# A change to a kernel

A Trainium2 kernel in raw Bass. Each change is traced through the code before it is run; then its result is given, and at the end why.

## The inputs

From the reference program:

~~~python
D_MODEL = 1024
BATCH = 1
SEQ = 512
DEPTH = 1
D_INNER = 2 * D_MODEL
D_ATTN = D_INNER // 2
D_SSM = D_INNER - D_ATTN
SB_HEAD_DIM = 64
SB_HEADS = D_ATTN // SB_HEAD_DIM
SSM_HEAD_DIM = 64
SSM_HEADS = D_SSM // SSM_HEAD_DIM
SSM_GROUPS = 2
SSM_STATE = 128
CONV_WIDTH = 4
SSD_CHUNK = 128
Q_BLOCK = 128
NORM_EPS = 1e-6
D_XBC = D_SSM + 2 * SSM_GROUPS * SSM_STATE
D_PROJ = 4 * D_ATTN + D_XBC + SSM_HEADS + D_SSM
DT_MIN = 1e-3
DT_MAX = 1e-1
DEPTH_2 = 2
N_MIXERS = 2
RWKV_HEAD = 64
RWKV_HEADS = D_MODEL // RWKV_HEAD
DECAY_LORA = 64
AAA_LORA = 64
MV_LORA = 32
GATE_LORA = 160
GN_EPS = 64e-5
N_RWKV_BRANCHES = 6
ATT_HEADS = 16
QK_HEAD = 64
V_HEAD = 64
Q_LORA = 256
KV_LORA = 128
IDX_HEADS = 8
IDX_DIM = 64
TOPK_MAX = 256
DSA_IN = Q_LORA + KV_LORA + IDX_DIM + IDX_HEADS
REL_BUCKETS = 32
REL_MAX_DIST = 128
D_FF = 2816
CONV_W = 3
DN_ALPHA = (2 * DEPTH_2) ** 0.25
DN_BETA = (8 * DEPTH_2) ** -0.25
LN_EPS = 1e-5
_drawn_inputs = setup_inputs
def setup_inputs(seed=0):
    out = dict(first_inputs(seed))
    for name, value in second_inputs(seed + 1).items():
        if name != "x":
            out[name + "_2"] = value
    return out
def setup_inputs(seed=0):
    import zlib
    import numpy as np
    out = dict(_drawn_inputs(seed))
    spreads = {}
    factors = {'conv_b': 6.389,
     'd_skip': 3.56,
     'rwkv_w1_2': 4.648,
     'rwkv_w2_2': 4.692,
     'rwkv_a0_2': 5.624,
     'rwkv_k_k_2': 8.0,
     'rwkv_k_a_2': 4.902,
     'rwkv_lnx_g_2': 8.0,
     'rwkv_lnx_b_2': 8.0,
     'dsa_q_norm_g_2': 8.0,
     'dsa_kv_norm_g_2': 8.0,
     'dsa_kidx_g_2': 8.0,
     'dsa_kidx_b_2': 8.0,
     'ffn_conv_b_2': 6.081}
    for name, (base, spread) in spreads.items():
        noise = np.random.default_rng([zlib.crc32(name.encode()), seed]).standard_normal(out[name].shape)
        drawn = base * np.exp(spread * noise) if base else spread * noise
        out[name] = jnp.asarray(drawn.astype(out[name].dtype))
    for name, factor in factors.items():
        out[name] = (out[name] * factor).astype(out[name].dtype)
    return out
~~~

## The kernel

This version passes the check below. Parts that the changes do not touch are left out, as marked.

~~~python
import numpy as np
import concourse.bass as bass
from concourse import mybir
from contextlib import ExitStack
P = 128
T = 512
D = 1024
KT = D // P
NB = T // P
HD = 64
H = D // HD
D_SSM = 1024
# ... lines 13 to 27 left out
SB_N = 1280
# ... lines 29 to 33 left out
COL_AT = {}
_n = 0
for _name, _w in COLS:
    COL_AT[_name] = _n
    _n += _w
N_COLS = _n
MATS = ["ident", "ones", "head_ones", "lt", "le", "gt", "neg_ge", "neg_ones", "flip", "neg_after", "lt_le64", "first64", "pairs64_0",
        "pairs64_1", "pairs64_2", "ident64"]
MAT_AT = {m: i for i, m in enumerate(MATS)}
# ... lines 43 to 55 left out
    return np.concatenate([np.asarray(out[m], np.float32) for m in MATS], axis=1)
# ... lines 57 to 75 left out
def program(nc, A, out, stop=None, dump=None):
# ... lines 77 to 85 left out
    def sem(name):
        section.append(nc.alloc_semaphore(name))
        return section[-1]
# ... lines 89 to 92 left out
    with ctx:
        F = [sb(f"act{i}", [P, KT, T]) for i in range(5)]
        ring = sb("weight_ring", [P, RING, CHUNK])
        cols = sb("cols", [P, N_COLS])
        squares = sb("squares", [P, len(MATS) * P])
        small = sb("small", [P, 256])
        mod = sb("mod", [P, 24])
        stat = sb("stat", [P, 2, T])
# ... lines 101 to 117 left out
        PS = ctx.enter_context(nc.psum_tensor("banks", [P, 8, T], f32))
        late = sb("late", [P, SB_N])
        aux = sb("aux", [P, 3584])
        ctx.callback(give_up, 0)
        restore("first")
        def col(name, i):
            return cols[:, COL_AT[name] + i:COL_AT[name] + i + 1]
        def mat(name):
            return squares[:, MAT_AT[name] * P:MAT_AT[name] * P + P]
        def mat4(name):
            return mat(name).unsqueeze(1).to_broadcast([P, 4, P])
        plan = []
        def planned(array, n_tiles, k_tiles, n_cols=P):
            for n in n_tiles:
# ... lines 132 to 141 stand in the diff
        planned(A["w_out"], range(16), 8)
        planned(A["w_rkv"], range(24), 8)
        planned(A["w_w1"], range(1), 8, 64)
        planned(A["w_a1"], range(1), 8, 64)
        planned(A["w_g1"], range(2), 8, 80)
        planned(A["w_o"], range(8), 8)
        planned(A["up0"], [i + j * FT for i in range(FT) for j in range(2)], 8)
        planned(A["down0"], range(FT), 8)
        planned(A["d_in"], range(4), 8)
        planned(A["d_widx"], range(1), 8, 8)
        planned(A["d_uq"], range(8), 2)
        planned(A["d_qidx"], range(4), 2)
        planned(A["d_wo"], range(8), 8)
# ... lines 155 to 157 left out
        weight_used = nc.alloc_semaphore("weight_used")
        stored = nc.alloc_semaphore("out_stored")
        at = {"issued": 0, "used": 0, "ahead": 0}
        def next_chunk(pe):
            i = at["used"]
            pe.wait_ge(weight_loaded[i % RING], 16 * (i // RING + 1))
            at["used"] += 1
            at["ahead"] = max(0, at["ahead"] - 1)
            return ring[:, i % RING, :]
# ... lines 167 to 169 left out
                def _(pe):
                    for p in programs:
                        p["tensor"](pe)
                @block.vector
                def _(dve):
                    for p in programs:
                        p["vector"](dve)
                @block.scalar
                def _(act):
                    for p in programs:
                        p["scalar"](act)
                @block.sync
                def _(sp):
                    stream(sp)
        def gemm_program(name, n_tiles, k_tiles, rhs, evac, n_cols=P, prepare=None, rhs_ready=None):
            per = -(-k_tiles // 8)
            first = at["used"] + at["ahead"]
            at["ahead"] += per * n_tiles
            names = list(evac)
            taken = {e: sem(name + "_taken_by_" + e) for e in names}
            who = lambda n: names[n % len(names)]
            nth = lambda n: n // len(names) + 1
            prepared = sem(name + "_prepared") if prepare else None
            def tensor(pe):
                for n in range(n_tiles):
                    if n >= 4:
                        pe.wait_ge(taken[who(n - 4)], nth(n - 4))
                    for k in range(k_tiles):
# ... lines 198 to 205 left out
                        if k % 8 == 7 or k == k_tiles - 1:
                            mm.then_inc(weight_used, 1)
            def run(e, eng):
                for n in range(n_tiles):
                    if who(n) == e:
                        eng.wait_ge(weight_used, first + per * (n + 1))
                        evac[e](eng, n, PS[0:n_cols, n % 4, :]).then_inc(taken[e], 1)
# ... lines 213 to 224 left out
        def split_program(name, k_tiles, rhs, evac, prepare=None, rhs_ready=None):
            x_high, x_low, w_high, w_low = open_split(name, 7, 2)
            first = at["used"] + at["ahead"]
            at["ahead"] += k_tiles
            (e, take), = evac.items()
            xh_made, xl_made, wh_made, wl_made, prepared, complete = (
                sem(f"{name}_{n}") for n in ("x_high", "x_low", "w_high", "w_low", "prepared", "complete"))
            def tensor(pe):
                for k in range(k_tiles):
# ... lines 234 to 244 left out
                    mm.then_inc(weight_used, 1)
            def take_all(eng):
                for n in range(8):
                    if n < 7:
                        eng.wait_ge(complete, n + 1)
                    else:
                        eng.wait_ge(weight_used, first + k_tiles)
                    take(eng, n, PS[:, n, :])
            def scalar(act):
                for k in range(k_tiles):
                    i = first + k
                    act.wait_ge(weight_loaded[i % RING], 16 * (i // RING + 1))
                    if k >= 2:
                        act.wait_ge(weight_used, i - 1)
                    nc.scalar.copy(w_high[:, k % 2, :], ring[:, i % RING, :]).then_inc(wh_made, 1)
# ... lines 260 to 263 left out
                    nc.scalar.copy(x_high[:, k % 2, :], rhs(k)).then_inc(xh_made, 1)
                if e == "act":
                    take_all(act)
            def vector(dve):
                if prepare:
                    prepare(0).then_inc(prepared, 1)
                for k in range(k_tiles):
# ... lines 271 to 273 left out
                    nc.vector.tensor_tensor(w_low[:, k % 2, :], ring[:, (first + k) % RING, :], w_high[:, k % 2, :].bitcast(f32), ALU.subtract).then_inc(wl_made, 1)
# ... lines 275 to 279 left out
        def split_chain(name, *jobs):
            x_high, x_low, w_high, w_low = open_split(name, 7, 2)
            first = at["used"] + at["ahead"]
# ... lines 283 to 285 left out
            xh_made, xl_made, wh_made, wl_made, prepared, complete, taken = (
                sem(f"{name}_{n}") for n in ("x_high", "x_low", "w_high", "w_low", "prepared", "complete", "taken"))
            n_prepared = [sum(1 for job, _ in steps[:s + 1] if job.get("prepare")) for s in range(len(steps))]
            def tensor(pe):
                for s, (job, k) in enumerate(steps):
# ... lines 291 to 310 left out
                    mm.then_inc(weight_used, 1)
            def take_all(eng, g):
                for n in range(8):
                    if n < 7:
                        eng.wait_ge(complete, 7 * g + n + 1)
                    else:
                        eng.wait_ge(weight_used, first + begins[g + 1])
                    jobs[g]["take"](eng, n, PS[:, n, :]).then_inc(taken, 1)
            def scalar(act):
                for s, (job, k) in enumerate(steps):
                    i = first + s
                    act.wait_ge(weight_loaded[i % RING], 16 * (i // RING + 1))
                    if s >= 2:
                        act.wait_ge(weight_used, i - 1)
                    nc.scalar.copy(w_high[:, s % 2, :], ring[:, i % RING, :]).then_inc(wh_made, 1)
# ... lines 326 to 329 left out
                    nc.scalar.copy(x_high[:, s % 2, :], job["rhs"](k)).then_inc(xh_made, 1)
# ... lines 331 to 335 left out
            def vector(dve):
# ... lines 337 to 343 left out
                for s, (job, k) in enumerate(steps):
                    prepare(s + 1)
                    dve.wait_ge(wh_made, s + 1)
                    nc.vector.tensor_tensor(w_low[:, s % 2, :], ring[:, (first + s) % RING, :], w_high[:, s % 2, :].bitcast(f32), ALU.subtract).then_inc(wl_made, 1)
# ... lines 348 to 358 left out
        def stream(sp):
            while at["issued"] < min(len(plan), at["used"] + RING):
                i = at["issued"]
                src, w = plan[i]
                if i >= RING:
                    sp.wait_ge(weight_used, i - RING + 1)
                sp.dma_start(ring[:, i % RING, 0:w], src).then_inc(weight_loaded[i % RING], 16)
                at["issued"] += 1
        def norm_program(name, x, n_tiles, n_channels, eps, gain, write, centered=False, bias=None, scratch=None, turn=0):
            summed, squared, eps_set, fixed = sem(name + "_summed"), sem(name + "_squared"), sem(name + "_eps_set"), sem(name + "_fixed")
            centred, rooted, scaled, shifted = sem(name + "_centred"), sem(name + "_rooted"), sem(name + "_scaled"), sem(name + "_shifted")
            sq = scratch
            means, squares_sum, root, eps_col = PS[:, 4 + 2 * turn, :], PS[:, 5 + 2 * turn, :], stat[:, turn, :], small[:, 250 + turn:251 + turn]
            sums = 1 if centered else 0
            def tensor(pe):
                if centered:
                    for i in range(n_tiles):
                        mm = nc.tensor.matmul(means, mat("ones"), x(i), start=i == 0, stop=i == n_tiles - 1)
                    mm.then_inc(summed, 1)
                for i in range(n_tiles):
                    pe.wait_ge(squared, i + 1)
                    mm = nc.tensor.matmul(squares_sum, mat("ones"), sq(i), start=i == 0, stop=i == n_tiles - 1)
                mm.then_inc(summed, 1)
            def scalar(act):
                for i in range(n_tiles):
                    if centered:
                        act.wait_ge(centred, i + 1)
                    nc.scalar.activation(sq(i), x(i), ACT.Square, scale=n_channels ** -0.5).then_inc(squared, 1)
                act.wait_ge(eps_set, 1)
                act.wait_ge(summed, sums + 1)
                nc.scalar.activation(root, squares_sum, ACT.Abs_reciprocal_sqrt, bias=eps_col).then_inc(rooted, 1)
                if bias is not None:
                    for i in range(n_tiles):
                        act.wait_ge(scaled, i + 1)
                        nc.scalar.activation(write(i), write(i), ACT.Identity, bias=bias(i)).then_inc(shifted, 1)
            def vector(dve):
                nc.vector.memset(eps_col, eps).then_inc(eps_set, 1)
                if centered:
                    dve.wait_ge(summed, 1)
                    for i in range(n_tiles):
                        nc.vector.scalar_tensor_tensor(out=x(i), in0=means, scalar=-1.0 / n_channels, in1=x(i),
                                                       op0=ALU.mult, op1=ALU.add).then_inc(centred, 1)
                dve.wait_ge(rooted, 1)
                fix = stat[:, 1 - turn, :]
                nc.vector.scalar_tensor_tensor(out=fix, in0=squares_sum, scalar=eps_col, in1=root, op0=ALU.add, op1=ALU.mult).then_inc(fixed, 1)
                dve.wait_ge(fixed, 1)
                nc.vector.scalar_tensor_tensor(out=fix, in0=fix, scalar=-0.5, in1=root, op0=ALU.mult, op1=ALU.mult).then_inc(fixed, 1)
                dve.wait_ge(fixed, 2)
                nc.vector.scalar_tensor_tensor(out=root, in0=fix, scalar=1.5, in1=root, op0=ALU.add, op1=ALU.mult).then_inc(fixed, 1)
                dve.wait_ge(fixed, 3)
                for i in range(n_tiles):
                    nc.vector.scalar_tensor_tensor(out=write(i), in0=x(i), scalar=gain(i), in1=root,
                                                   op0=ALU.mult, op1=ALU.mult).then_inc(scaled, 1)
            def written(pe, i):
                if bias is not None:
                    pe.wait_ge(shifted, i + 1)
                else:
                    pe.wait_ge(scaled, i + 1)
# ... lines 417 to 419 left out
        def loads(name, pairs):
            loaded = sem(name)
            with nc.Block() as block:
                @block.scalar
                def _(act):
                    for dst, src in pairs:
                        act.dma_start(dst, src).then_inc(loaded, 16)
                    act.wait_ge(loaded, 16 * len(pairs))
                @block.sync
                def _(sp):
                    stream(sp)
# ... lines 431 to 436 left out
        def checkpoint(name, ap=None):
            if stop == name:
                w = sem("dumped")
                with nc.Block() as block:
                    @block.sync
                    def _(sp):
                        sp.dma_start(dump, ap).then_inc(w, 16)
                        for i in range(RING):
                            sp.wait_ge(weight_loaded[i], 16 * len(range(i, at["issued"], RING)))
                        sp.wait_ge(w, 16)
                raise Stop
# ... lines 448 to 482 stand in the diff
                  dict(k_tiles=8, rhs=rows(h), ready=h_ready, by="act", take=lambda e, n, b: nc.scalar.mul(q[:, n, :], b, HD ** -0.5)),
                  dict(k_tiles=8, rhs=rows(h), by="act", take=copy_act(rows(k_))),
                  dict(k_tiles=8, rhs=rows(h), by="act", tokens=True, take=copy_act(lambda n: v_tok[:, n // 2, n % 2 * T:(n % 2 + 1) * T]))))
        restore("k")
        checkpoint("v", v[:, :, :])
        o = F[2]
# ... lines 489 to 491 left out
        third = lambda t, i: t[:, :, :].rearrange("p a b -> p (a b)")[:, i * SB_N:(i + 1) * SB_N]
        zs, soft, wts = [third(F[5], i) for i in range(3)], [third(F[6], i) for i in range(3)], [aux[:, 0:SB_N], aux[:, SB_N:2 * SB_N]]
        neg_ge_r, neg_ones_r, ident_r, late_r = (mats_r[:, i * P:(i + 1) * P] for i in range(4))
        zb = PS[:, 0:3, :].rearrange("p a b -> p (a b)")
        wb = PS[:, 3:6, :].rearrange("p a b -> p (a b)")
        z_ready, z_copied, size_ready, exped, logged = (sem("sb_" + n) for n in ("z_ready", "z_copied", "size", "exp_done", "log_done"))
# ... lines 498 to 503 stand in the diff
            @block.tensor
            def _(pe):
                def score(hh, dst, i):
                    nc.tensor.matmul(dst[:, SB_AT[i]:SB_AT[i] + SB_W[i]], head(k_, hh, i * P, (i + 1) * P),
                                     head(q, hh, i * P, T), start=i < 3, stop=False, skip_group_check=True)
                def hide_late(dst):
                    for i in range(NB):
                        mm = nc.tensor.matmul(dst[:, SB_AT[i]:SB_AT[i] + P], ident_r, late_r, start=False, stop=False, skip_group_check=True)
# ... lines 512 to 517 stand in the diff
                        for half in range(2):
                            mm = nc.tensor.matmul(PS[half * HD:(half + 1) * HD, 6 + p % 2, i * P:T],
                                                  v_tok[:, i, (2 * p + half) * HD:(2 * p + half + 1) * HD],
                                                  wts[half][:, SB_AT[i]:SB_AT[i] + SB_W[i]], start=i == 0, stop=i == NB - 1)
                    mm.then_inc(o_ready, 1)
                def sums(n):
                    pe.wait_ge(low_ready, n + 1)
                    for group in (range(1), range(1, NB)):
                        for part in (sp_high, sp_low):
                            for i in group:
                                for j in range(i, NB):
                                    mm = nc.tensor.matmul(wb[:, SB_AT[i] + (j - i) * P:SB_AT[i] + SB_W[i]], neg_ge_r if i == j else neg_ones_r,
                                                          part[:, n % 3, SB_AT[j]:SB_AT[j] + SB_W[j]], start=False, stop=False, skip_group_check=True)
# ... lines 531 to 538 left out
                for n in range(H):
                    if n + 3 < H:
                        pe.wait_ge(z_copied, n + 3)
                    for i in range(NB):
                        if n + 3 < H:
                            score(n + 3, zb, i)
                        if n and i < 2:
                            pe.wait_ge(w_exped, 2 * n - 1 + i)
                        score(n, wb, i)
# ... lines 548 to 553 stand in the diff
                products(H // 2 - 1)
            @block.vector
            def _(dve):
                def size(n):
                    dve.wait_ge(z_copied, n + 1)
                    if n >= 3:
                        dve.wait_ge(low_ready, n - 2)
                    nc.vector.scalar_tensor_tensor(out=soft[n % 3], in0=zs[n % 3], scalar=-1.0, in1=zs[n % 3], op0=ALU.mult, op1=ALU.min).then_inc(size_ready, 1)
                def softplus(n):
                    dve.wait_ge(logged, n + 1)
                    nc.vector.scalar_tensor_tensor(out=soft[n % 3], in0=zs[n % 3], scalar=0.0, in1=soft[n % 3], op0=ALU.max, op1=ALU.add).then_inc(soft_ready, 1)
                    dve.wait_ge(soft_ready, n + 1)
                    if n >= 3:
                        dve.wait_ge(w_ready, 2 * (n - 2))
# ... lines 568 to 573 stand in the diff
                nc.vector.tensor_copy(late_r, late[:, 0:P]).then_inc(mats_ready, 1)
                size(0)
                size(1)
                softplus(0)
                size(2)
                softplus(1)
                softplus(2)
                for n in range(H):
                    if n + 3 < H:
# ... lines 583 to 588 stand in the diff
            def _(act):
                def out_pair(p):
                    act.wait_ge(o_ready, p + 1)
                    nc.scalar.mul(o[:, p, :], PS[:, 6 + p % 2, :], EXP_UP).then_inc(o_taken, 1)
                def take_z(n):
                    act.wait_ge(z_ready, n + 1)
                    if n >= 3:
                        act.wait_ge(soft_ready, n - 2)
                    nc.scalar.copy(zs[n % 3], zb[:, 0:SB_N]).then_inc(z_copied, 1)
                def logs(n):
# ... lines 599 to 601 left out
                    nc.scalar.activation(soft[n % 3], soft[n % 3], ACT.Ln, bias=1.0, scale=EXP_UP).then_inc(logged, 1)
# ... lines 603 to 624 left out
            def _(sp):
                stream(sp)
        restore("after_sb")
        checkpoint("o", o[:, :, :])
        def conv_program(name, n_tiles, rhs, taps, w_col, b_col, dst, pair_out=None, split=None):
            first = at["used"] + at["ahead"]
            at["ahead"] += n_tiles
            step, silu_done = sem(name + "_step"), sem(name + "_silu")
            per_pair = 2 * taps + 1
            if split:
                x_high, x_low, w_high, w_low, x_src, x_ready = split
                xh_made, xl_made, wh_made, wl_made = (sem(f"{name}_{n}") for n in ("x_high", "x_low", "w_high", "w_low"))
            def high_of_weights(n):
                i = first + n
                nc.scalar.wait_ge(weight_loaded[i % RING], 16 * (i // RING + 1))
                if n >= 2:
                    nc.scalar.wait_ge(weight_used, i - 1)
                nc.scalar.copy(w_high[:, n % 2, :], ring[:, i % RING, :]).then_inc(wh_made, 1)
# ... lines 643 to 648 left out
            def tensor(pe):
                for n in range(n_tiles):
# ... lines 651 to 665 left out
                    mm.then_inc(weight_used, 1)
            def vector(dve):
# ... lines 668 to 673 left out
                for n in range(n_tiles):
                    dve.wait_ge(weight_used, first + n + 1)
                    if split and n + 2 < n_tiles:
                        low_of_weights(n + 2)
                    nc.vector.tensor_scalar(dst(n), PS[:, n % 4, :], w_col(n, taps - 1), b_col(n), ALU.mult, ALU.add).then_inc(step, 1)
                    for j in range(1, taps):
                        dve.wait_ge(step, steps(n) - taps + j)
                        nc.vector.scalar_tensor_tensor(out=dst(n)[:, j:], in0=PS[:, n % 4, 0:T - j], scalar=w_col(n, taps - 1 - j),
                                                       in1=dst(n)[:, j:], op0=ALU.mult, op1=ALU.add).then_inc(step, 1)
# ... lines 683 to 686 left out
            def scalar(act):
                if split:
                    for n in range(2):
                        high_of_weights(n)
                    for k in range(8):
                        if x_ready:
                            x_ready(act, k)
                        nc.scalar.copy(x_high[:, k, :], x_src(k)).then_inc(xh_made, 1)
                for n in range(n_tiles):
# ... lines 696 to 700 left out
                    nc.scalar.activation(dst(n), dst(n), ACT.Silu).then_inc(silu_done, 1)
# ... lines 702 to 707 left out
                def _(dve):
                    nc.vector.tensor_tensor(dst, a, b, ALU.mult)
                @block.sync
                def _(sp):
                    stream(sp)
# ... lines 713 to 728 left out
        dt_step, dt_act = sem("dt_step"), sem("dt_act")
        first = at["used"]
        with nc.Block() as block:
            @block.tensor
            def _(pe):
                w = next_chunk(pe)
                for b in range(NB):
                    for k in range(8):
                        mm = nc.tensor.matmul(PS[:, 0, b * H:(b + 1) * H], h[:, k, b * P:(b + 1) * P], w[:, k * H:(k + 1) * H], start=k == 0, stop=k == 7)
                mm.then_inc(weight_used, 1)
            @block.scalar
            def _(act):
                nc.scalar.activation(by_block(ea_), over_blocks("a_log"), ACT.Exp).then_inc(dt_act, 1)
                act.wait_ge(dt_step, 2)
                nc.scalar.activation(m_, m_, ACT.Exp).then_inc(dt_act, 1)
                act.wait_ge(dt_act, 2)
                nc.scalar.activation(m_, m_, ACT.Ln, bias=1.0).then_inc(dt_act, 1)
            @block.vector
            def _(dve):
                dve.wait_ge(weight_used, first + 1)
                nc.vector.tensor_tensor(by_block(z_), by_block(PS[:, 0, 0:64]), over_blocks("dt_bias"), ALU.add).then_inc(dt_step, 1)
                dve.wait_ge(dt_step, 1)
                nc.vector.tensor_scalar(m_, z_, 80.0, None, ALU.min).then_inc(dt_step, 1)
                dve.wait_ge(dt_act, 3)
                nc.vector.tensor_tensor(dt_, m_, z_, ALU.max).then_inc(dt_step, 1)
                dve.wait_ge(dt_step, 3)
                nc.vector.scalar_tensor_tensor(out=da_, in0=dt_, scalar=-1.0, in1=ea_, op0=ALU.mult, op1=ALU.mult).then_inc(dt_step, 1)
            @block.sync
            def _(sp):
                stream(sp)
# ... lines 759 to 766 left out
        zeroed = sem("state_zeroed")
        with nc.Block() as block:
            @block.vector
            def _(dve):
                nc.vector.memset(state, 0.0).then_inc(zeroed, 1)
# ... lines 772 to 780 left out
                    nc.tensor.matmul(PS[:, 0, 16:32], mat("ones"), da_c, start=True, stop=True).then_inc(cums, 1)
# ... lines 782 to 836 left out
                def _(act):
                    act.wait_ge(vec, 1)
                    nc.scalar.activation(etot, total, ACT.Exp).then_inc(sca, 1)
                    act.wait_ge(vec, 2)
                    nc.scalar.activation(cend, cend, ACT.Exp).then_inc(sca, 1)
                    act.wait_ge(vec, 4)
                    nc.scalar.copy(b_tok, PS[:, 3, 0:2 * P]).then_inc(sca, 1)
                    for q4 in range(4):
                        act.wait_ge(vec, 6 + 2 * q4)
                        nc.scalar.activation(c_exp[:, q4 * T:(q4 + 1) * T], PS[:, 4 + q4, :], ACT.Exp).then_inc(sca, 1)
                        act.wait_ge(vec, 7 + 2 * q4)
                        part = seg[:, q4 * T:(q4 + 1) * T]
                        nc.scalar.activation(part, part, ACT.Exp).then_inc(sca, 1)
# ... lines 850 to 867 left out
        norm_ssm, y_ssm_ready = norm_program("norm_ssm", rows(F[3]), 8, D, 1e-6, lambda i: col("ssm_norm_gain", i), rows(y_ssm),
                                             scratch=rows(F[6]))
# ... lines 870 to 883 left out
                def _(dve):
                    nc.vector.tensor_tensor(dst[:, :, 1:T], x[:, :, 0:T - 1], x[:, :, 1:T], ALU.subtract)
                    nc.vector.tensor_scalar(dst[:, :, 0:1], x[:, :, 0:1], -1.0, None, ALU.mult)
                @block.sync
                def _(sp):
                    stream(sp)
# ... lines 890 to 896 left out
                def _(pe):
                    for n in range(8):
                        if n >= 4:
                            pe.wait_ge(taken, n - 3)
                        for j, (w, hid) in enumerate(parts):
                            mm = nc.tensor.matmul(PS[:, n % 4, :], w[:, n * P:(n + 1) * P], hid, start=j == 0, stop=j == len(parts) - 1)
                        mm.then_inc(ready, 1)
# ... lines 904 to 909 left out
                    def _(act):
                        run(act)
                else:
                    @block.vector
                    def _(dve):
                        run(dve)
# ... lines 916 to 955 left out
            def _(act):
                for i in range(8):
                    act.wait_ge(e1, i + 1)
                    nc.scalar.activation(tmp[:, i, :], kk[:, i, :], ACT.Square).then_inc(e2, 1)
                act.wait_ge(e3, 1)
                nc.scalar.activation(sums16, PS[0:H, 0, :], ACT.Sqrt).then_inc(e2, 1)
# ... lines 962 to 1011 left out
            def _(act):
                act.wait_ge(s1, 13)
                nc.scalar.activation(ALL(sig), ALL(sig), ACT.Exp, scale=-C0).then_inc(s2, 1)
                act.wait_ge(s1, 15)
                nc.scalar.activation(ALL(sig), ALL(tmp), ACT.Exp, scale=C0).then_inc(s2, 1)
                act.wait_ge(s2, 2)
                nc.scalar.activation(ALL(tmp), ALL(tmp), ACT.Exp, scale=-C0).then_inc(s2, 1)
                nc.scalar.activation(e_mid, mid, ACT.Exp, scale=-C0).then_inc(s2, 1)
# ... lines 1020 to 1034 left out
            def _(dve):
                nc.vector.memset(S_, 0.0).then_inc(s_zero, 1)
# ... lines 1037 to 1047 left out
        with nc.Block() as block:
# ... lines 1049 to 1173 left out
            def _(dve):
                def take_gram(i, n, x):
# ... lines 1176 to 1184 left out
                    bank, dst = (2 * x, with_b[c % 4]) if n in (1, 3) else (2 * x, with_k[c % 4])
# ... lines 1186 to 1234 left out
            def _(pool):
                for c in range(NCH):
                    i, x = c // 2, c % 2
                    nt = with_b[c % 4].rearrange("p (h w) -> p h w", h=8)[:, :, 0:LC]
                    pool.wait_ge(gram_moved, 6 * i + 2 * x + 1)
                    nc.gpsimd.tensor_tensor(by_pair(G_[x]), by_pair(G_[x]), over_pairs(ident64), ALU.add).then_inc(start_made, 1)
                    pool.wait_ge(gram_moved, 6 * i + 2 * x + 2)
                    nc.gpsimd.tensor_tensor(by_pair(GT_[c % 4]), nt, over_pairs(first_mask_t), ALU.mult).then_inc(start_made, 1)
                    pool.wait_ge(start_made, 3 * c + 2)
                    nc.gpsimd.tensor_tensor(by_pair(GT_[c % 4]), by_pair(GT_[c % 4]), over_pairs(ident64), ALU.add).then_inc(start_made, 1)
# ... lines 1245 to 1261 left out
        yy, sq = r, tmp
# ... lines 1263 to 1266 left out
            def _(pe):
                for i in range(8):
                    mm = nc.tensor.matmul(PS[:, i, :], mat("head_ones"), yy[:, i, :], start=True, stop=True).then_inc(n3, 1)
                for i in range(8):
                    pe.wait_ge(n2, i + 1)
                    mm = nc.tensor.matmul(PS[0:H, 0, :], of_heads[:, i * H:(i + 1) * H], sq[:, i, :], start=i == 0, stop=i == 7)
                mm.then_inc(n3, 1)
                pe.wait_ge(n1, 10)
                for i in range(8):
                    nc.tensor.matmul(PS[:, i, :], to_heads[:, i * P:(i + 1) * P], sums16, start=True, stop=True).then_inc(n3, 1)
# ... lines 1277 to 1293 left out
            def _(act):
                for i in range(8):
                    act.wait_ge(n1, i + 1)
                    nc.scalar.activation(sq[:, i, :], yy[:, i, :], ACT.Square, scale=HD ** -0.5).then_inc(n2, 1)
                act.wait_ge(n1, 9)
                act.wait_ge(n3, 9)
                nc.scalar.activation(sums16, PS[0:H, 0, :], ACT.Sqrt, bias=small[0:H, 250:251]).then_inc(n2, 1)
# ... lines 1301 to 1310 left out
        def layer_norm(layer, which):
            i0 = (2 * layer + which) * 8
            return norm_program(f"ln{layer}{which}", rows(x), 8, D, 1e-5, lambda i: col("ln_g", i0 + i), rows(x), centered=True,
                 bias=lambda i: col("ln_b", i0 + i), scratch=rows(F[3]))
# ... lines 1315 to 1333 left out
        first = at["used"]
        with nc.Block() as block:
            @block.tensor
            def _(pe):
                w = next_chunk(pe)
                for b in range(NB):
                    for k in range(8):
                        mm = nc.tensor.matmul(PS[:, 0, b * 8:(b + 1) * 8], x[:, k, b * P:(b + 1) * P], w[:, k * 8:(k + 1) * 8], start=k == 0, stop=k == 7)
                mm.then_inc(weight_used, 1)
            @block.vector
            def _(dve):
                dve.wait_ge(weight_used, first + 1)
                nc.vector.tensor_scalar(w_idx, PS[:, 0, 0:32], 8 ** -0.5 * 64 ** -0.5, None, ALU.mult).then_inc(w_idx_taken, 1)
            @block.sync
            def _(sp):
                stream(sp)
        norm("norm_cq", c_q, 2, 256, 1e-6, lambda i: col("q_norm_g", i), c_q, scratch=rows(F[8]))
        norm("norm_ckv", lambda i: c_kv, 1, P, 1e-6, lambda i: col("kv_norm_g", 0), lambda i: c_kv, scratch=rows(F[8]))
        norm("norm_kidx", lambda i: k_idx, 1, P, 1e-5, lambda i: col("kidx_g", 0), lambda i: k_idx, centered=True,
             bias=lambda i: col("kidx_b", 0), scratch=rows(F[8]))
# ... lines 1354 to 1369 left out
            def _(pe):
                nc.tensor.matmul(PS[0:16, 0, :], rb, oneh[:, 0:T], start=True, stop=True)
                nc.tensor.matmul(PS[0:16, 1, 0:P], rb, oneh[:, T:BAND], start=True, stop=True).then_inc(band_made, 1)
                for b in range(NB):
                    mm = nc.tensor.transpose(PS[:, 2, b * P:(b + 1) * P], low[:, 2, b * P:(b + 1) * P], mat("ident"))
                mm.then_inc(tok_made, 1)
            @block.scalar
            def _(act):
                act.wait_ge(band_made, 1)
                nc.scalar.copy(band, PS[0:16, 0:2, :].rearrange("p a b -> p (a b)")[:, 0:BAND]).then_inc(band_taken, 1)
                act.wait_ge(tok_made, 1)
                nc.scalar.copy(ckv_tok, PS[:, 2, :]).then_inc(tok_taken, 1)
            @block.sync
            def _(sp):
                sp.wait_ge(band_taken, 1)
                sp.dma_start(band_dram.ap(), band).then_inc(band_stored, 16)
                sp.wait_ge(band_stored, 16)
                for i in range(2):
                    src = bass.AP(band_dram, i * 8 * BAND, [[1, P], [BAND, 8], [1, T]])
                    sp.dma_start(toep[i][:, :, :], src).then_inc(toep_loaded, 16)
                stream(sp)
# ... lines 1391 to 1394 left out
        with nc.Block() as block:
            @block.tensor
            def _(pe):
                for b in range(1, NB):
                    n = (b + 1) * P
                    for i in range(8):
                        half_p = slice(i % 2 * HD, (i % 2 + 1) * HD)
                        if b > 1:
                            pe.wait_ge(sc_relu, 8 * (b - 2) + i + 1)
                        nc.tensor.matmul(PS[:, i, 0:n], qi[half_p, i // 2, b * P:(b + 1) * P], low[half_p, 3, 0:n], start=True, stop=True).then_inc(sc_made, 1)
            @block.scalar
            def _(act):
                for b in range(1, NB):
                    n = (b + 1) * P
                    for i in range(8):
                        act.wait_ge(sc_made, 8 * (b - 1) + i + 1)
                        if b > 1:
                            act.wait_ge(sc_added, 9 * (b - 2) + i + 1)
                        nc.scalar.activation(rel[i][:, 0:n], PS[:, i, 0:n], ACT.Relu).then_inc(sc_relu, 1)
            @block.vector
            def _(dve):
# ... lines 1416 to 1442 left out
                nc.vector.tensor_copy(mask[:, 0, 0:P], mat("neg_after")).then_inc(select, 1)
            @block.sync
            def _(sp):
                sp.wait_ge(toep_loaded, 32)
        LG_BANK = [(2, 0), (3, 0), (2, P), (4, 0)]
# ... lines 1448 to 1455 left out
        (qa_made, qa_moved, lg_made, lg_masked, negated, exped, inverted, scaled, pt_made, pt_moved, ol_made, ol_moved,
         oo_made, oo_moved) = (sem("dsa_" + n) for n in names)
        with nc.Block() as block:
            @block.tensor
            def _(pe):
# ... lines 1461 to 1467 left out
                def logits(hh):
# ... lines 1469 to 1471 left out
                    for b in range(NB):
                        n = (b + 1) * P
                        bank, at0 = LG_BANK[b]
# ... lines 1475 to 1478 left out
                def turn(hh):
                    pe.wait_ge(scaled, 4 * hh + 4)
# ... lines 1481 to 1515 left out
            def _(dve):
                for hh in range(H):
# ... lines 1518 to 1521 left out
                    for b in range(NB):
                        n = (b + 1) * P
                        bank, at0 = LG_BANK[b]
                        nc.vector.tensor_tensor_reduce(out=lg[p][:, L_AT[b]:L_AT[b] + n], in0=PS[:, bank, at0:at0 + n], in1=mask[:, b, 0:n],
                                                       scale=1.0, scalar=-3e38, op0=ALU.add, op1=ALU.max,
# ... lines 1527 to 1532 left out
                    for b in range(NB):
                        part = lg[p][:, L_AT[b]:L_AT[b] + (b + 1) * P]
                        nc.vector.tensor_scalar(part, part, rs[:, 4 * p + b:4 * p + b + 1], None, ALU.mult).then_inc(scaled, 1)
            @block.scalar
            def _(act):
                def absorbed(hh):
# ... lines 1539 to 1541 left out
                    nc.scalar.copy(qabs[hh % 2], PS[:, 0, :]).then_inc(qa_moved, 1)
# ... lines 1543 to 1552 left out
                for hh in range(H + 1):
                    if hh + 2 < H:
                        absorbed(hh + 2)
                    if hh < H:
# ... lines 1557 to 1559 left out
                        nc.scalar.copy(pt_, PS[:, 5:8, :].rearrange("p a b -> p (a b)")[:, 0:SB_N]).then_inc(pt_moved, 1)
                    if hh:
                        act.wait_ge(oo_made, hh)
                        half_p = slice((hh - 1) % 2 * HD, ((hh - 1) % 2 + 1) * HD)
                        nc.scalar.copy(att[half_p, (hh - 1) // 2, :], PS[half_p, 0, :]).then_inc(oo_moved, 1)
                    if hh + 1 < H:
                        exps(hh + 1)
                    if hh < H:
                        act.wait_ge(ol_made, hh + 1)
                        nc.scalar.copy(olat, PS[:, 1, :]).then_inc(ol_moved, 1)
# ... lines 1570 to 1573 left out
        with nc.Block() as block:
            @block.sync
            def _(sp):
                sp.dma_start(out, ALL(x)).then_inc(stored, 16)
                sp.wait_ge(stored, 16)
def weight_tiles(w, n_cols=P):
    k, n = w.shape
    return np.ascontiguousarray(w.reshape(k // P, P, n // n_cols, n_cols).transpose(2, 1, 0, 3).reshape(n // n_cols, P, -1))
def weight_rows(w):
    return np.ascontiguousarray(w).reshape(-1, P, D)
def columns(v):
    return np.ascontiguousarray(v).reshape(-1, P).T
def lay_out(i):
    row = lambda v: np.broadcast_to(v.reshape(1, -1), (P, v.size))
    c = {"c": columns(i["c"]), "b_ada": columns(i["b_ada"]), "norm_in_gain": columns(i["norm_in_gain"]),
# ... lines 1589 to 1595 left out
         "kv_norm_g": columns(i["dsa_kv_norm_g_2"]), "kidx_g": columns(np.tile(i["dsa_kidx_g_2"][0], 2)),
         "kidx_b": columns(np.tile(i["dsa_kidx_b_2"][0], 2)),
         "ffn_conv_w": columns(i["ffn_conv_w_2"]), "ffn_conv_b": columns(i["ffn_conv_b_2"])}
    w_in = i["w_in"][0]
    d_in = i["dsa_w_in_2"][0]
    at = D_XBC0 = 4096 + 1536
# ... lines 1602 to 1608 stand in the diff
         "w_rkv": weight_rows(i["rwkv_w_rkv_2"][0]),
         "w_w1": weight_tiles(i["rwkv_w1_2"][0], 64), "w_a1": weight_tiles(i["rwkv_a1_2"][0], 64),
         "w_g1": weight_tiles(i["rwkv_g1_2"][0], 80), "w_w2": i["rwkv_w2_2"][0], "w_a2": i["rwkv_a2_2"][0],
         "w_g2": i["rwkv_g2_2"][0], "w_o": weight_rows(i["rwkv_w_o_2"][0]),
         "d_in": weight_tiles(np.concatenate([d_in[:, :384], d_in[:, 384:448], d_in[:, 384:448]], axis=1)),
         "d_widx": weight_tiles(d_in[:, 448:456], 8),
         "d_uq": weight_tiles(i["dsa_w_uq_2"][0]), "d_uk": i["dsa_w_uk_2"][0].reshape(H // 2, P, P).transpose(1, 0, 2).reshape(P, -1),
         "d_uv": i["dsa_w_uv_2"][0].transpose(1, 0, 2).reshape(P, -1), "d_qidx": weight_tiles(i["dsa_w_qidx_2"][0]),
         "d_wo": weight_rows(i["dsa_w_o_2"][0]), "rel_bias": i["rel_bias_2"]}
    a["of_heads"], a["to_heads"] = head_selectors()
    for l in range(2):
        a[f"up{l}"] = weight_tiles(i["ffn_w_up_2"][l])
# ... lines 1621 to 1633 left out
~~~

## The check

Each version is built for the chip and then run in the instruction-level simulator with its race detector on. The run must end, and the outputs must be finite and agree with the reference within bounds. A version can fail by a data race, a semaphore race, a deadlock, NaN or inf, wrong values, a read of memory that it has not written, or a refusal by the build. The simulator fills memory that was never written with NaN and refuses most reads of bytes that still belong to an earlier tile.

## Change 1, to the kernel above

~~~diff
--- before.py
+++ after.py
@@ -132,10 +132,11 @@
                 for k in range(0, k_tiles, 8):
                     w = min(8, k_tiles - k)
                     plan.append((array[n, :, k * n_cols:(k + w) * n_cols], w * n_cols))
-        planned(A["w_ada"], range(24), 8)
+        planned(A["w_ada"], range(16), 8)
         planned(A["w_q"], range(8), 8)
         planned(A["w_k"], range(8), 8)
         planned(A["w_v"], range(8), 8)
+        planned(A["w_ada"], range(16, 24), 8)
         planned(A["w_in"], range(20), 8)
         planned(A["w_dt"], range(1), 8, 16)
         planned(A["w_z"], range(8), 8)
@@ -448,35 +449,93 @@
         def rows(t):
             return lambda i: t[:, i, :]
         x, h = F[0], F[1]
-        loads("inputs_loaded", [(cols[:, :], A["cols"]), (squares[:, :], A["squares"]), (x[:, :, :], A["xT"]),
-                                (late[:, :], A["late"])])
-        c_ready, mod_taken = sem("c_ready"), sem("mod_taken")
-        first = at["used"]
-        with nc.Block() as block:
-            @block.scalar
-            def _(act):
-                nc.scalar.activation(small[:, 0:8], cols[:, COL_AT["c"]:COL_AT["c"] + 8], ACT.Silu).then_inc(c_ready, 1)
-            @block.tensor
-            def _(pe):
-                pe.wait_ge(c_ready, 1)
-                for n in range(24):
-                    w = next_chunk(pe)
-                    for k in range(8):
-                        mm = nc.tensor.matmul(PS[:, 0, n:n + 1], w[:, k * P:(k + 1) * P], small[:, k:k + 1], start=k == 0, stop=k == 7)
-                    mm.then_inc(weight_used, 1)
-            @block.vector
-            def _(dve):
-                dve.wait_ge(weight_used, first + 24)
-                nc.vector.tensor_tensor(mod[:, :], PS[:, 0, 0:24], cols[:, COL_AT["b_ada"]:COL_AT["b_ada"] + 24], ALU.add).then_inc(mod_taken, 1)
-                dve.wait_ge(mod_taken, 1)
-                nc.vector.scalar_tensor_tensor(out=small[:, 8:16], in0=mod[:, 8:16], scalar=1.0,
-                                               in1=cols[:, COL_AT["norm_in_gain"]:COL_AT["norm_in_gain"] + 8],
-                                               op0=ALU.add, op1=ALU.mult).then_inc(mod_taken, 1)
-            @block.sync
-            def _(sp):
-                stream(sp)
-        norm_in, h_ready = norm_program("norm_in", rows(x), 8, D, 1e-6, lambda i: small[:, 8 + i:9 + i], rows(h),
-                                        bias=lambda i: mod[:, i:i + 1], scratch=rows(F[3]))
+        n_early = (MAT_AT["ones"] + 1) * P
+        c_ready, zeroed, mod_taken = sem("c_ready"), sem("rows_zeroed"), sem("mod_taken")
+        rows_made, rows_taken, cols_made = sem("ada_rows_made"), sem("ada_rows_taken"), sem("ada_cols_made")
+        cols_in, mats_in, rest_in, x_in = sem("cols_in"), sem("mats_in"), sem("rest_in"), [sem(f"x_in{i}") for i in range(4)]
+        squared, summed, rooted, fixed, eps_set = (sem("norm_in_" + n) for n in ("squared", "summed", "rooted", "fixed", "eps_set"))
+        scaled, shifted = sem("norm_in_scaled"), sem("norm_in_shifted")
+        root, fix, eps_col, sq = stat[:, 0, :], stat[:, 1, :], small[:, 250:251], F[3]
+        def ada_rows(pe, bank):
+            for k in range(8):
+                w, g = next_chunk(pe), k % 4 * 32
+                for half in range(2):
+                    mm = nc.tensor.matmul(PS[g:g + 1, bank + half, :], small[:, k:k + 1], w[:, half * T:(half + 1) * T],
+                                          start=k < 4, stop=k >= 4, skip_group_check=True)
+                mm.then_inc(weight_used, 1)
+            return mm
+        def ada_cols(row_of, bank, at_col):
+            for n in range(8):
+                mm = nc.tensor.matmul(PS[:, bank, at_col + n:at_col + n + 1], row_of(n), mat("ones")[:, 0:1], start=True, stop=True, skip_group_check=True)
+            return mm
+        def first_tensor(pe):
+            pe.wait_ge(c_ready, 1)
+            pe.wait_ge(zeroed, 4)
+            ada_rows(pe, 0)
+            pe.wait_ge(mats_in, 16)
+            for i in range(KT):
+                pe.wait_ge(squared, i + 1)
+                mm = nc.tensor.matmul(PS[:, 5, :], mat("ones"), sq[:, i, :], start=i == 0, stop=i == KT - 1)
+            mm.then_inc(summed, 1)
+            pe.wait_ge(rows_taken, 2)
+            ada_cols(lambda n: aux[:, n * P:(n + 1) * P], 4, 0).then_inc(cols_made, 1)
+            ada_rows(pe, 2)
+            pe.wait_ge(rows_taken, 4)
+            ada_cols(lambda n: aux[:, D + n * P:D + (n + 1) * P], 6, 0).then_inc(cols_made, 1)
+        def first_scalar(act):
+            act.dma_start(cols[:, :], A["cols"]).then_inc(cols_in, 16)
+            act.dma_start(squares[:, 0:n_early], A["squares"][:, 0:n_early]).then_inc(mats_in, 16)
+            for i in range(0, KT, 2):
+                act.dma_start(x[:, i:i + 2, :], A["xT"][:, i:i + 2, :]).then_inc(x_in[i // 2], 16)
+            act.dma_start(squares[:, n_early:], A["squares"][:, n_early:]).then_inc(rest_in, 16)
+            act.dma_start(late[:, :], A["late"]).then_inc(rest_in, 16)
+            act.wait_ge(cols_in, 16)
+            nc.scalar.activation(small[:, 0:8], cols[:, COL_AT["c"]:COL_AT["c"] + 8], ACT.Silu).then_inc(c_ready, 1)
+            for i in range(KT):
+                act.wait_ge(x_in[i // 2], 16)
+                nc.scalar.activation(sq[:, i, :], x[:, i, :], ACT.Square, scale=D ** -0.5).then_inc(squared, 1)
+            act.wait_ge(weight_used, 8)
+            for half in range(2):
+                nc.scalar.copy(aux[:, half * T:(half + 1) * T], PS[:, half, :]).then_inc(rows_taken, 1)
+            act.wait_ge(eps_set, 1)
+            act.wait_ge(summed, 1)
+            nc.scalar.activation(root, PS[:, 5, :], ACT.Abs_reciprocal_sqrt, bias=eps_col).then_inc(rooted, 1)
+            act.wait_ge(weight_used, 16)
+            for half in range(2):
+                nc.scalar.copy(aux[:, D + half * T:D + (half + 1) * T], PS[:, 2 + half, :]).then_inc(rows_taken, 1)
+            act.wait_ge(mod_taken, 3)
+            for i in range(KT):
+                act.wait_ge(scaled, i + 1)
+                nc.scalar.activation(h[:, i, :], h[:, i, :], ACT.Identity, bias=mod[:, i:i + 1]).then_inc(shifted, 1)
+            act.wait_ge(rest_in, 32)
+        def first_vector(dve):
+            for bank in range(4):
+                nc.vector.memset(PS[:, bank, :], 0.0).then_inc(zeroed, 1)
+            nc.vector.memset(eps_col, 1e-6).then_inc(eps_set, 1)
+            b_ada = cols[:, COL_AT["b_ada"]:COL_AT["b_ada"] + 24]
+            dve.wait_ge(cols_in, 16)
+            dve.wait_ge(cols_made, 1)
+            nc.vector.tensor_tensor(mod[:, 8:16], PS[:, 4, 0:8], b_ada[:, 8:16], ALU.add).then_inc(mod_taken, 1)
+            dve.wait_ge(mod_taken, 1)
+            nc.vector.scalar_tensor_tensor(out=small[:, 8:16], in0=mod[:, 8:16], scalar=1.0,
+                                           in1=cols[:, COL_AT["norm_in_gain"]:COL_AT["norm_in_gain"] + 8],
+                                           op0=ALU.add, op1=ALU.mult).then_inc(mod_taken, 1)
+            dve.wait_ge(rooted, 1)
+            nc.vector.scalar_tensor_tensor(out=fix, in0=PS[:, 5, :], scalar=eps_col, in1=root, op0=ALU.add, op1=ALU.mult).then_inc(fixed, 1)
+            dve.wait_ge(fixed, 1)
+            nc.vector.scalar_tensor_tensor(out=fix, in0=fix, scalar=-0.5, in1=root, op0=ALU.mult, op1=ALU.mult).then_inc(fixed, 1)
+            dve.wait_ge(fixed, 2)
+            nc.vector.scalar_tensor_tensor(out=root, in0=fix, scalar=1.5, in1=root, op0=ALU.add, op1=ALU.mult).then_inc(fixed, 1)
+            dve.wait_ge(fixed, 3)
+            dve.wait_ge(mod_taken, 2)
+            for i in range(KT):
+                nc.vector.scalar_tensor_tensor(out=h[:, i, :], in0=x[:, i, :], scalar=small[:, 8 + i:9 + i], in1=root,
+                                               op0=ALU.mult, op1=ALU.mult).then_inc(scaled, 1)
+            dve.wait_ge(cols_made, 2)
+            nc.vector.tensor_tensor(mod[:, 0:8], PS[:, 6, 0:8], b_ada[:, 0:8], ALU.add).then_inc(mod_taken, 1)
+        at["ahead"] += 16
+        norm_in = {"tensor": first_tensor, "vector": first_vector, "scalar": first_scalar}
+        h_ready = lambda eng, i: eng.wait_ge(shifted, i + 1)
         q, k_, v = F[2], F[3], F[4]
         v_tok = v[:, :, :].rearrange("p a b -> p (a b)").rearrange("p (b c) -> p b c", b=NB)
         run_stage(norm_in, split_chain("qkv",
@@ -498,6 +557,8 @@
         soft_ready, high_ready, low_ready = sem("sb_soft_ready"), sem("sb_high_ready"), sem("sb_low_ready")
         w_ready, w_exped, wts_ready = sem("w_ready"), sem("w_exped"), sem("wts_ready")
         o_ready, o_taken, mats_ready = sem("o_ready"), sem("o_taken"), sem("sb_mats_ready")
+        gate_zeroed, gate_taken, gate_cols, gate_done = sem("gate_zeroed"), sem("gate_rows_taken"), sem("gate_cols_made"), sem("gate_done")
+        gate_first = at["used"]
         with nc.Block() as block:
             def head(t, hh, a, b):
                 return t[hh % 2 * HD:(hh % 2 + 1) * HD, hh // 2, a:b]
@@ -512,6 +573,8 @@
                     return mm
                 def products(p):
                     pe.wait_ge(wts_ready, 2 * p + 2)
+                    if p == 0:
+                        pe.wait_ge(gate_done, 1)
                     if p >= 2:
                         pe.wait_ge(o_taken, p - 1)
                     for i in range(NB):
@@ -548,6 +611,12 @@
                     if n + 3 < H:
                         hide_late(zb).then_inc(z_ready, 1)
                     hide_late(wb)
+                    if n == 0:
+                        pe.wait_ge(gate_zeroed, 2)
+                        ada_rows(pe, 6)
+                    if n == 1:
+                        pe.wait_ge(gate_taken, 2)
+                        ada_cols(lambda i: stat[:, i // 4, i % 4 * P:(i % 4 + 1) * P], 6, 0).then_inc(gate_cols, 1)
                     if n >= 2 and n % 2 == 0:
                         products(n // 2 - 1)
                     sums(n)
@@ -568,6 +637,8 @@
                     nc.vector.tensor_copy(sp_high[:, n % 3, :], soft[n % 3]).then_inc(high_ready, 1)
                     dve.wait_ge(high_ready, n + 1)
                     nc.vector.tensor_tensor(sp_low[:, n % 3, :], soft[n % 3], sp_high[:, n % 3, :].bitcast(f32), ALU.subtract).then_inc(low_ready, 1)
+                for half in range(2):
+                    nc.vector.memset(PS[:, 6 + half, :], 0.0).then_inc(gate_zeroed, 1)
                 nc.vector.tensor_copy(neg_ge_r, mat("neg_ge")).then_inc(mats_ready, 1)
                 nc.vector.tensor_copy(neg_ones_r, mat("neg_ones")).then_inc(mats_ready, 1)
                 nc.vector.tensor_copy(ident_r, mat("ident")).then_inc(mats_ready, 1)
@@ -583,6 +654,13 @@
                         size(n + 3)
                     dve.wait_ge(w_exped, 2 * n + 2)
                     nc.vector.tensor_scalar(wts[n % 2], wts[n % 2], 1.0, None, ALU.min).then_inc(wts_ready, 1)
+                    if n == 0:
+                        dve.wait_ge(weight_used, gate_first + 8)
+                        for half in range(2):
+                            nc.vector.tensor_copy(stat[:, half, :], PS[:, 6 + half, :]).then_inc(gate_taken, 1)
+                    if n == 1:
+                        dve.wait_ge(gate_cols, 1)
+                        nc.vector.tensor_tensor(mod[:, 16:24], PS[:, 6, 0:8], cols[:, COL_AT["b_ada"] + 16:COL_AT["b_ada"] + 24], ALU.add).then_inc(gate_done, 1)
                     if n + 3 < H:
                         softplus(n + 3)
             @block.scalar
@@ -1602,7 +1680,7 @@
     a = {"xT": np.ascontiguousarray(i["x"][0].T.reshape(KT, P, T).transpose(1, 0, 2)),
          "cols": np.ascontiguousarray(np.concatenate([c[n] for n, _ in COLS], axis=1)),
          "squares": square_constants(), "late": late_constant(), "bucket1h": bucket_constant(),
-         "w_ada": weight_tiles(i["w_ada"][0]),
+         "w_ada": np.concatenate([weight_rows(i["w_ada"][0][:, n * D:(n + 1) * D]) for n in (1, 0, 2)]),
          "w_q": weight_rows(w_in[:, :D]), "w_k": weight_rows(w_in[:, D:2 * D]),
          "w_v": weight_rows(w_in[:, 2 * D:3 * D]), "w_in": weight_tiles(w_in[:, 3 * D:at]), "w_z": weight_rows(w_in[:, at + 16:]),
          "w_dt": weight_tiles(w_in[:, at:at + 16], 16), "w_out": weight_rows(i["w_out"][0]),
~~~

### Trace

1. Hunks in order.
 - Plan: the `w_ada` chunks split 16 / 8, the last eight after `w_v`.
 - First stage: `loads`, the ada block and `norm_program("norm_in")` give way to three hand-written engine programs. They touch banks 0-3 (rows), 4 and 6 (columns), 5 (squares), and `aux[:, 0:2048]`, `stat`, `small`, `mod`, `sq` = F[3]. About twenty semaphores are new.
 - sb block: four semaphores and `gate_first`.
 - `products`: a wait on `gate_done`.
 - PE loop: `ada_rows(pe, 6)` at n=0, `ada_cols` into bank 6 at n=1.
 - DVE: two memsets of banks 6 and 7; at n=0 copies to `stat`; at n=1 `mod[:, 16:24]`.
 - Host: `w_ada` becomes row chunks, column blocks in order (1, 0, 2).

2. Do the chunk layout and plan agree? `weight_rows` of a 1024 x 1024 block gives 8 chunks [128, 1024], so the array stays 24 x 128 x 1024 and `array[n, :, 0:1024]` fits. Plan positions: 0-7 are block 1, 8-15 block 0, 16-39 q, k, v, 40-47 block 2. Block 1 feeds `mod[:, 8:16]` (scale), block 0 feeds `mod[:, 0:8]` (bias), block 2 feeds `mod[:, 16:24]`. That matches the old columns.

3. Chunk counters. `at["ahead"] += 16` precedes `split_chain`, whose `first` is therefore 0 + 16 = 16. Tracing `first_tensor` takes chunks 0-15 and lowers `ahead` by one each. After the stage `used` is 40, so `gate_first` = 40 and `dve.wait_ge(weight_used, gate_first + 8)` asks for 48, the value after chunk 47. The waits for 8 and 16 in `first_scalar` match chunks 7 and 15. The removed `loads` also called `stream`, but `run_stage` has its own `stream(sp)`, traced after the PE, so chunks 0 onward are issued there.

4. Arithmetic of `ada_rows`. For k=0, g=0: lhsT `small[:, 0:1]` (K=128, M=1), rhs 512 columns, output `PS[0:1, bank, :]`, one full bank. k=1, 2, 3 go to partitions 32, 64, 96 with `start=True`; k=4 returns to partition 0 with start False, and k=7 ends at 96. Could the start at k=1 wipe the bits left by k=0? The Trainium skill, in "PSUM — Partial Sum Buffer", limits the clear to the bank times the quadrants written, so k=4 adds to k=0's row. Output starts 0/32/64/96 are the column tile positions that the TensorE page allows.

5. The other 124 partitions get no matmul data. Bits get set for the whole quadrant, but data there stays, and `nc.vector.memset(PS[:, bank, :], 0.0)` put zeros there before `pe.wait_ge(zeroed, 4)`. So the [128, 512] copies hold four partial rows and zeros, no NaN. `ada_cols` contracts 128 partitions against a column of ones: out[m, n] is the sum of the partials for channel 128n+m, which is the layout of `mod`. Each column has its own start/stop; clearing bits leaves the earlier columns' data.

6. Loads. `squares[:, 0:n_early]` covers `ident` and `ones` (256 columns); PE waits `mats_in` 16 before the first use of ones. Each x pair has its own semaphore. `rest_in` gathers two DMAs, but the only wait is for 32, the full total. DVE waits `cols_in`. DVE reads x after `rooted`, which follows `summed`, the eight `squared` and all `x_in` waits. `late` and the other squares are closed by ACT's final wait in `first_scalar`.

7. Same-engine dependencies on DVE. `eps_col` is a scalar in `fix` with no direct DVE wait; ACT waits `eps_set` before producing `rooted`, and DVE waits `rooted`, so the order is transitive. `mod[:, 8:16]` then `small[:, 8:16]`: wait `mod_taken` 1, then 2 before the scale loop. `fixed` 1, 2, 3 are each waited.

8. Deadlock in the first stage? PE: rows(0), squares, `rows_taken` 2, cols, rows(2), `rows_taken` 4, cols. ACT: squares, `weight_used` 8, two copies, `summed`, root, `weight_used` 16, two copies, `mod_taken` 3. DVE: `cols_made` 1, `rooted`, eight scales, `cols_made` 2, third `mod_taken`. PE's cols 2 needs only ACT copies placed before ACT's `mod_taken` wait, and DVE's scales do not wait on ACT's shifts. No cycle.

9. Banks. ACT reads 0-1 while PE may write 5; PE writes 2-3 while ACT reads 5 and DVE reads 4; PE writes 6 while DVE may read 5. Bank 5 passes from ACT to DVE through `rooted`. Then the chain reuses all eight banks: might PE write while DVE still reads bank 6? The chain's high operands are made by ACT copies that follow `act.wait_ge(mod_taken, 3)` in ACT's stream, and that third increment is DVE's last PSUM read here. The PE's waits on `wl_made` and `xl_made` lie in left-out lines; the operand data needs them. The same `mod_taken` wait covers `aux`, should `open_split` place a split buffer there.

10. sb block, n=0. PE scores, `z_ready`, `hide_late(wb)`, then `gate_zeroed` 2 (DVE's memsets come at its start) and rows into banks 6, 7. zb is banks 0-2, wb banks 3-5: disjoint. `sums(0)` follows. `small[:, 0:8]` must still hold silu(c); no printed line between overwrites it.

11. DVE at n=0 waits `w_exped` 2, then 48 (already passed, as the rows precede `sums(0)`), copies to `stat`, `gate_taken` 2, then `softplus(3)`. PE at n=1 has already waited `w_exped` 2 and `z_copied` 4, exactly what DVE's n=0 needs, so `gate_taken` brings no new cycle. `ada_cols` overwrites bank 6 after both copies. `z_ready` for head 4 comes before that wait, so DVE's `size(4)` is not starved.

12. n=1 on DVE: `w_exped` 4 needs `sums(1)`, which PE issues after `ada_cols`; then `gate_cols` 1 is already on its way and `gate_done` follows. PE at n=2 runs `products(0)` after `wts_ready` 2 and `gate_done` 1. Could the product into bank 6 meet DVE's read? `gate_done` is attached to that read. Bank 7's first product, p=1 at n=4, is later on PE. Last trip: `products(7)` has no new condition.

13. `stat` and `mod`: `stat` was last used by the finished norm; whether lines 489-491 alias it is not printed. `mod[:, 16:24]` is read by no printed line before the sb block ends. Operands are legal: DVE memsets PSUM in fp32, and each DVE instruction has at most one PSUM tensor input.

14. Weighing: no race, cycle, unwritten read or layout error emerged. The riskiest new access is the reuse of bank 6 by rows, columns and `products(0)`, closed by `gate_taken` 2 and `pe.wait_ge(gate_done, 1)`. The residual risk is a builder rule on one-row outputs at partition 96, or an unseen alias of `stat` or `small`. The forecast is a pass.

Verdict before the run: it passes the check (chance of passing: 84 in 100).

### Result

The version passed the check. It also gave the right result on a Trainium2 chip.

## Why change 1 passed

A near version failed with a semaphore race:

~~~text
SemaphoreRace: Activation (I-940) waits for semaphore $116 x_in >= 16, which can be met by Activation (I-931) (incremented it to 16) and also by Activation (I-934) (incremented it to 64): on hardware the wait may pass after either.
~~~

From that version to this one:

~~~diff
--- before.py
+++ after.py
@@ -453,5 +453,5 @@
         c_ready, zeroed, mod_taken = sem("c_ready"), sem("rows_zeroed"), sem("mod_taken")
         rows_made, rows_taken, cols_made = sem("ada_rows_made"), sem("ada_rows_taken"), sem("ada_cols_made")
-        cols_in, mats_in, x_in, rest_in = sem("cols_in"), sem("mats_in"), sem("x_in"), sem("rest_in")
+        cols_in, mats_in, rest_in, x_in = sem("cols_in"), sem("mats_in"), sem("rest_in"), [sem(f"x_in{i}") for i in range(4)]
         squared, summed, rooted, fixed, eps_set = (sem("norm_in_" + n) for n in ("squared", "summed", "rooted", "fixed", "eps_set"))
         scaled, shifted = sem("norm_in_scaled"), sem("norm_in_shifted")
@@ -487,5 +487,5 @@
             act.dma_start(squares[:, 0:n_early], A["squares"][:, 0:n_early]).then_inc(mats_in, 16)
             for i in range(0, KT, 2):
-                act.dma_start(x[:, i:i + 2, :], A["xT"][:, i:i + 2, :]).then_inc(x_in, 16)
+                act.dma_start(x[:, i:i + 2, :], A["xT"][:, i:i + 2, :]).then_inc(x_in[i // 2], 16)
             act.dma_start(squares[:, n_early:], A["squares"][:, n_early:]).then_inc(rest_in, 16)
             act.dma_start(late[:, :], A["late"]).then_inc(rest_in, 16)
@@ -493,5 +493,5 @@
             nc.scalar.activation(small[:, 0:8], cols[:, COL_AT["c"]:COL_AT["c"] + 8], ACT.Silu).then_inc(c_ready, 1)
             for i in range(KT):
-                act.wait_ge(x_in, 16 * (i // 2 + 1))
+                act.wait_ge(x_in[i // 2], 16)
                 nc.scalar.activation(sq[:, i, :], x[:, i, :], ACT.Square, scale=D ** -0.5).then_inc(squared, 1)
             act.wait_ge(weight_used, 8)
@@ -534,4 +534,5 @@
             dve.wait_ge(cols_made, 2)
             nc.vector.tensor_tensor(mod[:, 0:8], PS[:, 6, 0:8], b_ada[:, 0:8], ALU.add).then_inc(mod_taken, 1)
+        at["ahead"] += 16
         norm_in = {"tensor": first_tensor, "vector": first_vector, "scalar": first_scalar}
         h_ready = lambda eng, i: eng.wait_ge(shifted, i + 1)
~~~

The new first stage replaces `loads`, which waited once for `16 * len(pairs)`, with staged loads. The place most easily broken is the input x: four DMAs on the Activation queue, consumed pair by pair. Each adds 16 to its own semaphore, and `act.wait_ge(x_in[i // 2], 16)` asks for that semaphore's whole total, so only its own DMA can satisfy it.

The near version put all four on one `x_in` and waited `16 * (i // 2 + 1)`, that is 16, 32, 48, 64. Its message says the wait for 16 can be met by I-931 (to 16) and also by I-934 (to 64). Only the four x loads increment `x_in`, by 16 each, so these are the first and the fourth.

The deciding rule is on the DMA skill page: a DMA's 16 increments come from engines that finish independently, completion is not FIFO per issuing engine, and with two DMAs in flight on one semaphore a later one's increments can fill an earlier one's count. Square could then read an x pair not yet fully landed; that harm on a chip was not run here. `rest_in` still serves two DMAs, but its only wait is 32, their sum, so no partial count is trusted.

The diff also adds `at["ahead"] += 16`, which makes the chain's `first` 16 (step 3); the message does not concern that line.

The other risk, bank 6 used by rows, columns and `products(0)`, is ordered by `gate_taken` and `gate_done`.

The trace in hindsight. The forecast was right. Step 6 decided it: each x pair has its own semaphore, and `rest_in` is waited only at 32, the full total. Recounting gives the same numbers: chunks 0-15, 16-39 and 40-47, waits 8, 16 and 48, twenty semaphores declared in the first stage (nine of them under names that the old code also used), bank 7's first product at n=4.

Step 9 rests partly on left-out lines for the PE's waits on `wl_made` and `xl_made`, and step 13 on left-out lines for an alias of `stat`. The passing check settles both for the simulator, and the doubt in step 14 that the build might refuse one-row outputs at partition 96. The right result on the chip supports the layout too. Step 14 ranked bank 6 as riskiest; the near version's run shows the x loads were the nearer fault.

To carry over. When one bulk load is split into several DMAs consumed one at a time, check that every wait counts each increment of its semaphore that is ordered neither after the wait nor after the increments that it counts: one semaphore per piece, or a single wait for the sum, never a running multiple of 16 over DMAs in flight together.
